# A change to a kernel

A Trainium2 kernel in Tile for eight cores. Each change is traced through the code before it is run; then its result is given, and at the end why.

## The inputs

From the reference program:

~~~python
D_MODEL = 1024
BATCH = 1
SEQ = 2048
DEPTH = 1
MIX_WIDTH = D_MODEL
GLA_WIDTH = MIX_WIDTH // 2
GLA_HEADS = 4
GLA_DV = GLA_WIDTH // GLA_HEADS
GLA_DK = GLA_DV // 2
GLA_KEY_WIDTH = GLA_HEADS * GLA_DK
GATE_RANK = 16
GATE_TAU = 16.0
CHUNK = 64
FNET_WIDTH = MIX_WIDTH - GLA_WIDTH
FNET_GROUPS = 4
FNET_GDIM = FNET_WIDTH // FNET_GROUPS
LN_EPS = 1e-5
RMS_EPS = 1e-6
DEEPNORM_ALPHA = (2.0 * DEPTH) ** 0.25
DEEPNORM_BETA = (8.0 * DEPTH) ** -0.25
_SPLITS = [GLA_KEY_WIDTH,
           GLA_KEY_WIDTH,
           GLA_WIDTH,
           GATE_RANK,
           GATE_RANK,
           GLA_WIDTH,
           FNET_WIDTH,
           FNET_WIDTH]
IN_WIDTH = sum(_SPLITS)
_OFFSETS = list(np.cumsum(_SPLITS)[:-1])
kernel_name = "hybrid_gla_fnet_deepnorm_encoder"
_drawn_inputs = setup_float32
def setup_float32(seed: int = 0) -> dict:
    key = jax.random.key(0)
    ks = jax.random.split(key, 12)
    x = jax.random.normal(ks[0], (BATCH, SEQ, D_MODEL), jnp.float32)
    w_in = jax.random.normal(ks[1], (DEPTH, D_MODEL, IN_WIDTH), jnp.float32) * D_MODEL ** -0.5
    v0, v1 = 2 * GLA_KEY_WIDTH, 2 * GLA_KEY_WIDTH + GLA_WIDTH
    w_in = w_in.at[:, :, v0:v1].multiply(DEEPNORM_BETA)
    w_gate_up_fwd = jax.random.normal(ks[2], (DEPTH, GATE_RANK, GLA_KEY_WIDTH), jnp.float32) * GATE_RANK ** -0.5
    b_gate_fwd = jax.random.normal(ks[3], (DEPTH, GLA_KEY_WIDTH), jnp.float32) * 0.1
    w_gate_up_bwd = jax.random.normal(ks[4], (DEPTH, GATE_RANK, GLA_KEY_WIDTH), jnp.float32) * GATE_RANK ** -0.5
    b_gate_bwd = jax.random.normal(ks[5], (DEPTH, GLA_KEY_WIDTH), jnp.float32) * 0.1
    gla_norm_g = 1.0 + 0.02 * jax.random.normal(ks[6], (DEPTH, GLA_WIDTH), jnp.float32)
    w_fnet = jax.random.normal(ks[7], (DEPTH, FNET_GROUPS, FNET_GDIM, FNET_GDIM), jnp.float32) * FNET_GDIM ** -0.5
    w_out = jax.random.normal(ks[8], (DEPTH, MIX_WIDTH, D_MODEL), jnp.float32) * (MIX_WIDTH ** -0.5 * DEEPNORM_BETA)
    ln_g = 1.0 + 0.02 * jax.random.normal(ks[9], (DEPTH, D_MODEL), jnp.float32)
    ln_b = 0.02 * jax.random.normal(ks[10], (DEPTH, D_MODEL), jnp.float32)
    return {"x": x, "w_in": w_in, "w_gate_up_fwd": w_gate_up_fwd, "b_gate_fwd": b_gate_fwd,
            "w_gate_up_bwd": w_gate_up_bwd, "b_gate_bwd": b_gate_bwd, "gla_norm_g": gla_norm_g,
            "w_fnet": w_fnet, "w_out": w_out, "ln_g": ln_g, "ln_b": ln_b}
def setup_float32(seed=0):
    import zlib
    import numpy as np
    out = dict(_drawn_inputs(seed))
    spreads = {}
    factors = {'w_gate_up_fwd': 4.062,
     'b_gate_fwd': 8.0,
     'w_gate_up_bwd': 3.977,
     'b_gate_bwd': 8.0,
     'gla_norm_g': 8.0,
     'ln_g': 2.85,
     'ln_b': 2.921}
    for name, (base, spread) in spreads.items():
        noise = np.random.default_rng([zlib.crc32(name.encode()), seed]).standard_normal(out[name].shape)
        drawn = base * np.exp(spread * noise) if base else spread * noise
        out[name] = __import__('jax').numpy.asarray(drawn.astype(out[name].dtype))
    for name, factor in factors.items():
        out[name] = (out[name] * factor).astype(out[name].dtype)
    return out
def setup_inputs():
    return {k: jnp.asarray(v).astype(jnp.bfloat16) for k, v in setup_float32(0).items()}
~~~

## The kernel

This version passes the check below.

~~~python
import numpy as np
import ml_dtypes
import concourse.bass as bass
from concourse import mybir
from concourse.replica_groups import get_cc_xor_peer_info
BF = mybir.dt.bfloat16
F32 = mybir.dt.float32
AF = mybir.ActivationFunctionType
ALU = mybir.AluOpType
NPBF = ml_dtypes.bfloat16
S, D = 2048, 1024
GROUPS = [list(range(8))]
ALPHA = 2.0 ** 0.25
KN = 129
def input_shard_spec():
    return {}
def _shared_consts():
    r = np.arange(128)
    i_ = np.eye(128)
    s, t = r[:, None], r[None, :]
    f = -1.0 / 16.0
    parts = {
        "I": i_,
        "ON": np.stack([r >= 0, r <= 63, r >= 64], 1) * f,
        "TF": np.concatenate([(s <= t) * 1.0 - (s <= 63), (s > t) * 1.0], 1) * f,
        "TB": np.concatenate([(s >= t) * 1.0 - (s >= 64), (s < t) * 1.0], 1) * f,
        "MF": (s < t) * 1.0 + 2.0 * (s == t),
        "MB": (s > t) * 1.0,
        "CC": np.cos(2 * np.pi * s * t / 128),
        "SC": np.sin(2 * np.pi * s * t / 128),
        "O1": np.full((128, 128), 1.0 / 128),
    }
    off, o = {}, 0
    for k, v in parts.items():
        off[k] = o
        o += v.shape[1]
    return np.concatenate(list(parts.values()), 1).astype(NPBF), off
def _core_tables():
    n = np.arange(1024) + 0.5
    tabs = []
    for c in range(8):
        k = np.arange(KN) + 128 * c
        th = 2 * np.pi * n[:, None] * k[None, :] / S
        cs = np.cos(th).reshape(8, 128, KN).transpose(1, 0, 2)
        sn = np.sin(th).reshape(8, 128, KN).transpose(1, 0, 2)
        al = np.cos(np.pi * k / S)[None].repeat(128, 0)
        be = np.sin(np.pi * k / S)[None].repeat(128, 0)
        tabs.append(np.concatenate([cs.reshape(128, -1), sn.reshape(128, -1), al, be, be, -al], 1))
    return np.stack(tabs).astype(NPBF)
def kernel(tc, ins, outs):
    nc = tc.nc
    x, w_in, w_out = ins["x"], ins["w_in"], ins["w_out"]
    out = outs[0]
    cst_np, co = _shared_consts()
    ctab_np = _core_tables()
    cst_d = nc.inline_tensor(cst_np, name="cst_tab")
    ctab_d = nc.inline_tensor(ctab_np, name="core_tab")
    pid = nc.sync.partition_id()
    NCST = cst_np.shape[1]
    NTAB = ctab_np.shape[2]
    PE, ACT, DVE, POOL = (getattr(mybir.EngineType, n) for n in ("PE", "Activation", "DVE", "Pool"))
    with tc.sbuf_pool(name="sb", bufs=1) as sb, tc.psum_pool(name="pp", bufs=8) as pp, tc.manual_schedule(engines={PE, ACT, DVE}):
        def ps(shape, dtype=F32):
            return pp.tile(shape, dtype, tag="ps", name="ps")
        def T(shape, dtype=BF, name=None):
            return sb.tile(shape, dtype, name=name)
        ident = T([128, 128], name="ident")
        cst = T([128, NCST], name="cst")
        xab = T([128, 2, D], name="xab")
        wvg = T([128, 8, 544], name="wvg")
        wbig = T([128, 4, 8, 512], name="wbig")
        wqk, wu, wzg, wzf = (wbig[:, i] for i in range(4))
        wo = T([128, 8, D], name="wo")
        w2 = T([33, 512], name="w2")
        wf = T([128, 512], name="wf")
        tab = T([128, NTAB], name="tab")
        lng = T([128, D], name="lng")
        lnb = T([128, D], name="lnb")
        gg = T([128, 4], name="gg")
        def win(c0, c1, a0=0, a1=8):
            return w_in[0, a0 * 128:a1 * 128, c0:c1].rearrange("(a p) c -> p a c", p=128)
        warm = T([128, 512], name="warm")
        nc.vector.memset(warm[:], 0.0)
        nc.vector.memset(w2[:], 0.0)
        nc.scalar.dma_start(out=ident[:], in_=cst_d[:, 0:128])
        nc.scalar.dma_start(out=wvg[:, 0:2], in_=win(512, 1056, 0, 2))
        nc.scalar.dma_start(out=w2[0:16, 0:256], in_=ins["w_gate_up_fwd"][0, :, :])
        nc.scalar.dma_start(out=w2[16:32, 256:512], in_=ins["w_gate_up_bwd"][0, :, :])
        nc.scalar.dma_start(out=w2[32:33, 0:256], in_=ins["b_gate_fwd"][0:1, :])
        nc.scalar.dma_start(out=w2[32:33, 256:512], in_=ins["b_gate_bwd"][0:1, :])
        nc.sync.dma_start(out=xab[:, 0, :], in_=x[0, bass.ds(pid * 128, 128), :])
        nc.sync.dma_start(out=xab[:, 1, :], in_=x[0, bass.ds(pid * (-128) + 1920, 128), :])
        nc.sync.dma_start(out=wvg[:, 2:5], in_=win(512, 1056, 2, 5))
        nc.sync.dma_start(out=wvg[:, 5:8], in_=win(512, 1056, 5, 8))
        nc.sync.dma_start(out=wqk[:, :, 256:512], in_=win(256, 512))
        nc.sync.dma_start(out=cst[:], in_=cst_d[:, :])
        nc.sync.dma_start(out=wu, in_=win(1568, 2080))
        nc.sync.dma_start(out=wqk[:, :, 0:256], in_=win(0, 256))
        nc.sync.dma_start(out=wzg, in_=win(1056, 1568))
        nc.sync.dma_start(out=wzf, in_=win(2080, 2592))
        def load_after(prod, dst, src):
            ld = nc.sync.dma_start(out=dst, in_=src)
            tc.add_manual_dep(ld.ins, prod.ins.name, mybir.DependencyInfo(mybir.DependencyClass.Sync, mybir.DependencyReason.DATA), reason="load")
        def C(name, lo=0, n=128):
            return cst[:, co[name] + lo: co[name] + lo + n]
        eps_r = T([128, 1], F32, name="eps_r")
        eps_l = T([128, 1], F32, name="eps_l")
        nc.vector.memset(eps_r[:], 1e-6)
        nc.vector.memset(eps_l[:], 1e-5 / ALPHA ** 2)
        gT = T([33, 256], name="gT")
        nc.vector.memset(gT[32:33, :], 1.0)
        nc.scalar.preload_act_table_set("natural_log_exp_and_others")
        mm = nc.tensor.matmul
        pw = ps([128, 512])
        def keep_warm(k, n=512):
            for _ in range(k):
                mm(pw[:, 0:n], lhsT=warm[:, 0:128], rhs=warm[:, 0:n], start=True, stop=True)
        keep_warm(10)
        xT = T([128, 8, 256], name="xT")
        for t in range(2):
            p = ps([128, 8, 128], BF)
            ts = slice(t * 128, (t + 1) * 128)
            for d in range(8):
                nc.tensor.transpose(p[:, d, :], xab[:, t, d * 128:(d + 1) * 128], ident[:])
            nc.vector.tensor_copy(xT[:, 0:5, ts], p[:, 0:5])
            nc.scalar.copy(xT[:, 5:8, ts], p[:, 5:8])
            keep_warm(1)
        xTr = T([128, 8, 128], name="xTr")
        nc.gpsimd.tensor_copy(xTr[:], xT[:, :, 255:127:-1])
        keep_warm(1)
        pg = ps([32, 256])
        pv = [ps([128, 512]) for _ in range(2)]
        L, v = [None, None], [None, None]
        def decay():
            p, y = [], []
            for t in range(2):
                p.append(ps([128, 512]))
                mm(p[t][:], lhsT=gT[:, t * 128:(t + 1) * 128], rhs=w2[:], start=True, stop=True)
            for t in range(2):
                y.append(sb.tile([128, 512], F32, name="gy", tag="f512", bufs=2))
                nc.vector.tensor_scalar(y[t][:], p[t][:], -40.0, None, op0=ALU.max)
                nc.scalar.activation(y[t][:], y[t][:], AF.Exp, scale=-1.0)
                nc.scalar.activation(y[t][:], y[t][:], AF.Ln, bias=1.0)
            for t in range(2):
                L[t] = T([128, 512], name=f"L{t}")
                nc.vector.scalar_tensor_tensor(L[t][:], p[t][:], -1.0, y[t][:], op0=ALU.mult, op1=ALU.max)
        def vpart(t, d0, d1):
            for d in range(d0, d1):
                mm(pv[t][:], lhsT=xT[:, d, t * 128:(t + 1) * 128], rhs=wvg[:, d, 0:512], start=d == 0, stop=d == 7)
        def gpart(d0, d1):
            for d in range(d0, d1):
                mm(pg[:], lhsT=wvg[:, d, 512:544], rhs=xT[:, d, :], start=d == 0, stop=d == 7)
        vpart(0, 0, 2)
        gpart(0, 2)
        vpart(1, 0, 2)
        gpart(2, 5)
        vpart(0, 2, 5)
        vpart(1, 2, 5)
        gpart(5, 8)
        nc.vector.tensor_copy(gT[0:32, :], pg[:])
        vpart(0, 5, 8)
        decay()
        vpart(1, 5, 8)
        for t in range(2):
            v[t] = T([128, 512], name=f"v{t}")
            nc.scalar.copy(v[t][:], pv[t][:])
        def projT(w, c0):
            p = ps([128, 2, 256])
            for j in range(2):
                for d in range(8):
                    mm(p[:, j, :], lhsT=w[:, d, c0 + j * 128:c0 + (j + 1) * 128], rhs=xT[:, d, :], start=d == 0, stop=d == 7)
            return p
        qT = T([128, 2, 2, 128], name="qT")
        kT = T([128, 2, 2, 128], name="kT")
        p = projT(wqk, 256)
        nc.vector.tensor_copy(kT[:].rearrange("p a t i -> p a (t i)"), p[:])
        send = T([128, 8, 2, 66], name="send")
        s5 = send[:].rearrange("p (e h) s f -> p e h s f", h=2)
        ens, kds = [], []
        pA = ps([128, 512])
        def upart(d0, d1):
            for d in range(d0, d1):
                mm(pA[:], lhsT=xT[:, d, 0:128], rhs=wu[:, d, :], start=d == 0, stop=d == 7)
        for t in range(2):
            if t == 1:
                upart(0, 2)
            p = ps([128, 512])
            mm(p[:, 0:256], lhsT=C("TF", 128), rhs=L[t][:, 0:256], start=True, stop=True)
            mm(p[:, 256:512], lhsT=C("TB", 128), rhs=L[t][:, 256:512], start=True, stop=True)
            en = sb.tile([128, 2, 256], BF, name="en", tag="en", bufs=2)
            nc.scalar.activation(en[:].rearrange("p a b -> p (a b)"), p[:], AF.Exp)
            ens.append(en)
        pt = ps([128, 2, 4, 2])
        for dr in range(2):
            for a in range(2):
                for t in range(2):
                    s = t if dr == 0 else 1 - t
                    mm(pt[:, :, dr * 2 + a, s], lhsT=L[t][:, dr * 256 + a * 128:dr * 256 + (a + 1) * 128],
                       rhs=C("ON", 0, 3)[:, 0:3:2] if dr else C("ON", 0, 2), start=True, stop=True)
        decm = T([128, 2, 4, 2], F32, name="decm")
        nc.scalar.activation(decm[:], pt[:], AF.Exp)
        dec = decm[:, 0]
        pk = ps([128, 2, 2, 128], BF)
        for t in range(2):
            for a in range(2):
                nc.tensor.transpose(pk[:, t, a, :], kT[:, a, t, :], ident[:])
        for t in range(2):
            kd = sb.tile([128, 2, 256], BF, name="kd", tag="kd", bufs=2)
            nc.vector.tensor_tensor(kd[:], pk[:, t].rearrange("p a i -> p (a i)").unsqueeze(1).broadcast_to([128, 2, 256]), ens[t][:], op=ALU.mult)
            kds.append(kd)
        for vh in range(2):
            nc.vector.tensor_copy(s5[:, :, vh, :, 64], dec)
            nc.vector.tensor_tensor(s5[:, :, vh, :, 65], dec, s5[:, :, vh, :, 64], op=ALU.subtract)
        upart(2, 7)
        for t in range(2):
            p = ps([128, 2, 4, 64])
            for dr in range(2):
                for h in range(4):
                    r0 = 64 * (h % 2)
                    mm(p[r0:r0 + 64, dr, 2 * (h // 2):2 * (h // 2) + 2, :].rearrange("p a f -> p (a f)"), lhsT=kds[t][:, dr, h * 64:(h + 1) * 64],
                       rhs=v[t][:, h * 128:(h + 1) * 128], start=True, stop=True)
            nc.vector.tensor_copy(send[:, 0:4, t, 0:64], p[:, 0])
            last = nc.scalar.copy(send[:, 4:8, 1 - t, 0:64], p[:, 1])
        recv = T([128, 8, 2, 66], name="recv")
        with tc.collective(replica_groups=GROUPS, shared_outs=[recv[:]], sems=1) as cc:
            inc = cc.remote_dma_broadcast_einops(recv[:].rearrange("p r s f -> p r (s f)"), send[:].rearrange("p r s f -> p r (s f)"),
                                                 remote_sem=cc.sems[0], rearrange="R P S F -> S P R F")
            cc.wait_inc(cc.sems[0], inc, acquire=[recv[:]])
        load_after(last, wf[:].rearrange("p (g d) -> p g d", g=4), ins["w_fnet"][0].rearrange("g c d -> c g d"))
        load_after(last, gg[:], ins["gla_norm_g"][0, :].rearrange("(h p) -> p h", p=128))
        load_after(last, tab[:], ctab_d[bass.ds(pid, 1), :, :].rearrange("o p f -> p (o f)"))
        upart(7, 8)
        ua = T([128, 512], F32, name="ua")
        nc.scalar.copy(ua[:], pA[:])
        pB = ps([128, 512])
        for d in range(8):
            mm(pB[:], lhsT=xTr[:, d, :], rhs=wu[:, d, :], start=d == 0, stop=d == 7)
        umine = T([128, 1024], name="umine")
        nc.vector.tensor_tensor(umine[:, 0:512], ua[:], pB[:], op=ALU.add)
        nc.vector.tensor_tensor(umine[:, 512:1024], ua[:], pB[:], op=ALU.subtract)
        uall = T([128, 8, 1024], name="uall")
        with tc.collective(replica_groups=GROUPS, shared_outs=[uall[:]], sems=1) as cc:
            inc = cc.remote_dma_broadcast_einops(uall[:], umine[:], remote_sem=cc.sems[0], repeat="R p f -> S p R f")
            cc.wait_inc(cc.sems[0], inc, acquire=[uall[:]])
        mb = T([128, 128], mybir.dt.uint16, name="mb")
        nc.gpsimd.tensor_copy(mb[:], C("MB"))
        ggb = T([128, 4, 128], name="ggb")
        nc.vector.tensor_scalar(ggb[:], gg[:].unsqueeze(2).broadcast_to([128, 4, 128]), 1.0 / ALPHA, None, op0=ALU.mult)
        ab = tab[:, 16 * KN:20 * KN].rearrange("p (w a k) -> p w a k", w=2, a=2)
        def silu(w, t):
            ts = slice(t * 128, (t + 1) * 128)
            p = ps([128, 4, 128])
            for j in range(4):
                for d in range(8):
                    mm(p[:, j, :], lhsT=w[:, d, j * 128:(j + 1) * 128], rhs=xT[:, d, ts], start=d == 0, stop=d == 7)
            s = sb.tile([128, 4, 128], BF, name="sz", tag="sz", bufs=4)
            nc.scalar.activation(s[:], p[:], AF.Silu)
            return s
        def gate_mul(t, s):
            nc.vector.tensor_tensor(s[:], s[:], ggb[:], op=ALU.mult)
        dsum = T([128, 8, 2], F32, name="dsum")
        st = T([128, 16, 64], F32, name="st")
        back = T([128, 8, 2, 64], name="back")
        nc.vector.memset(st[:, 0, :], 0.0)
        nc.vector.tensor_tensor(dsum[:], recv[:, :, :, 64], recv[:, :, :, 65], op=ALU.add)
        order = [(r, 0) for r in range(8)] + [(r, 1) for r in range(7, -1, -1)]
        def step(i):
            r, s = order[i]
            nc.vector.scalar_tensor_tensor(st[:, i + 1, :], st[:, i, :], dsum[:, r, s:s + 1], recv[:, r, s, 0:64], op0=ALU.mult, op1=ALU.add)
            if i == 6:
                nc.gpsimd.tensor_copy(back[:, :, 0, :], st[:, 0:8, :])
        for i in range(3):
            step(i)
        p = projT(wqk, 0)
        nc.vector.tensor_scalar(qT[:].rearrange("p a t i -> p a (t i)"), p[:], 0.125, None, op0=ALU.mult)
        Adiag, qS, qms, kms, factors, qs_ops = [None, None], [], [], [], [], []
        for dr in range(2):
            ex = T([128, 2, 2, 128], name=f"ex{dr}")
            nx = T([128, 2, 2, 128], name=f"nx{dr}")
            p = ps([128, 2, 2, 128])
            for t in range(2):
                for a in range(2):
                    mm(p[:, t, a, :], lhsT=L[t][:, dr * 256 + a * 128:dr * 256 + (a + 1) * 128],
                       rhs=C("TB" if dr else "TF"), start=True, stop=True)
            nc.scalar.activation(ex[:], p[:], AF.Exp)
            nc.scalar.activation(nx[:], p[:], AF.Exp, scale=-1.0)
            qm = T([128, 2, 2, 128], name=f"qm{dr}")
            km = T([128, 2, 2, 128], name=f"km{dr}")
            qs = T([128, 2, 2, 128], name=f"qs{dr}")
            for t in range(2):
                factors.append((qm[:, t], qT[:, :, t, :], ex[:, t]))
                factors.append((km[:, t], kT[:, :, t, :], nx[:, t]))
            qs_ops.append((dr, qs, qm))
            qS.append(qs)
            qms.append(qm)
            kms.append(km)
        for i, (o, f0, f1) in enumerate(factors):
            nc.vector.tensor_tensor(o, f0, f1, op=ALU.mult)
            step(i + 3)
        mask_f = C("MF").unsqueeze(1).broadcast_to([128, 4, 128])
        mask_b = mb[:].unsqueeze(1).broadcast_to([128, 4, 128])
        def scores(dr):
            pj = [ps([128, 4, 128]) for _ in range(2)]
            for t in range(2):
                for a in range(2):
                    for j in range(2):
                        r = slice(64 * j, 64 * j + 64)
                        mm(pj[j][:, t * 2 + a, :], lhsT=kms[dr][r, t, a, :], rhs=qms[dr][r, t, a, :], start=True, stop=True)
            for j in range(2):
                if dr == 0:
                    Adiag[j] = T([128, 4, 128], name=f"A{j}")
                    ins_ = nc.vector.tensor_tensor(Adiag[j][:], pj[j][:], mask_f, op=ALU.mult)
                else:
                    ins_ = nc.vector.copy_predicated(Adiag[j][:], mask_b, pj[j][:])
            return ins_
        nc.scalar.preload_act_table_set("silu_and_others")
        szgA = silu(wzg, 0)
        for i in range(11, 15):
            step(i)
        last = nc.vector.tensor_copy(back[:, :, 1, :], st[:, 15:7:-1, :])
        Sin = T([128, 2, 8, 64], name="Sin")
        with tc.collective(replica_groups=GROUPS, shared_outs=[Sin[:]], sems=1) as cc:
            inc = cc.remote_dma_broadcast_einops(Sin[:], back[:], remote_sem=cc.sems[0], rearrange="R P S s F -> S P s R F")
            cc.wait_inc(cc.sems[0], inc, acquire=[Sin[:]])
        last = scores(0)
        wov = w_out[0].rearrange("(a p) d -> p a d", p=128)
        load_after(last, wo[:, 0:4], wov[:, 0:4])
        load_after(last, wo[:, 4:8], wov[:, 4:8])
        load_after(last, lng[:], ins["ln_g"][0, :].partition_broadcast(128))
        load_after(last, lnb[:], ins["ln_b"][0, :].partition_broadcast(128))
        szgB = silu(wzg, 1)
        scores(1)
        for dr, qs, qm in qs_ops:
            for t in range(2):
                for a in range(2):
                    s = t if dr == 0 else 1 - t
                    nc.vector.tensor_scalar(qs[:, t, a, :], qm[:, t, a, :], decm[:, 1, dr * 2 + a, s:s + 1], None, op0=ALU.mult)
        gate_mul(0, szgA)
        gate_mul(1, szgB)
        szfA = silu(wzf, 0)
        m1 = T([128, 512], name="m1")
        m2 = T([128, 512], name="m2")
        nm2 = T([128, 512], name="nm2")
        mscale = 1.0 / (512 * ALPHA)
        p = ps([128, 512])
        mm(p[:], lhsT=C("CC"), rhs=wf[:], start=True, stop=True)
        nc.scalar.activation(m1[:], p[:], AF.Copy, scale=mscale)
        p = ps([128, 512])
        mm(p[:], lhsT=C("SC"), rhs=wf[:], start=True, stop=True)
        nc.scalar.activation(m2[:], p[:], AF.Copy, scale=mscale)
        nc.scalar.activation(nm2[:], p[:], AF.Copy, scale=-mscale)
        nc.scalar.preload_act_table_set("natural_log_exp_and_others")
        mix = T([128, 8, 256], name="mix")
        dv = tab[:, 0:16 * KN].rearrange("p (e a k) -> p e a k", e=2, a=8)
        rt = T([128, 4, 2, KN], name="rt")
        o2s, poss = [], []
        def attend(t):
            o2 = sb.tile([128, 2, 256], BF, name="o2", tag="o2", bufs=2)
            pos = [ps([128, 2, 128]) for _ in range(2)]
            for j in range(2):
                for a in range(2):
                    h = 2 * a + j
                    mm(pos[j][:, a, :], lhsT=v[t][:, h * 128:(h + 1) * 128], rhs=Adiag[j][:, t * 2 + a, :], start=a == 0, stop=False)
            for a in range(2):
                for dr in range(2):
                    s = t if dr == 0 else 1 - t
                    for j in range(2):
                        r = slice(64 * j, 64 * j + 64)
                        mm(pos[j][:, a, :], lhsT=Sin[r, s, dr * 4 + a * 2:dr * 4 + a * 2 + 2, :].rearrange("p h f -> p (h f)"),
                           rhs=qS[dr][r, t, a, :], start=False, stop=a == 1 and dr == 1)
            for j in range(2):
                nc.scalar.activation(o2[:, j], pos[j][:].rearrange("p a i -> p (a i)"), AF.Square)
            o2s.append(o2)
            poss.append(pos)
        def rms(t, szg):
            pm = ps([128, 2, 2, 128])
            mm(pm[:].rearrange("p j a i -> p (j a i)"), lhsT=C("O1"), rhs=o2s[t][:].rearrange("p j f -> p (j f)"), start=True, stop=True)
            rr = sb.tile([128, 2, 2, 128], F32, name="rr", tag="f512", bufs=2)
            nc.scalar.activation(rr[:], pm[:], AF.Ln, bias=eps_r[:])
            nc.scalar.activation(rr[:], rr[:], AF.Exp, scale=-0.5)
            o = T([128, 4, 128], name=f"on{t}")
            for j in range(2):
                nc.vector.tensor_tensor(o[:, j:4:2, :], poss[t][j][:], rr[:, j], op=ALU.mult)
            nc.vector.tensor_tensor(mix[:, 0:4, t * 128:(t + 1) * 128], o[:], szg[:], op=ALU.mult)
        def dft(g):
            p = ps([128, 2, KN])
            for e in range(2):
                for a in range(8):
                    mm(p[:, e, :], lhsT=uall[:, a, e * 512 + g * 128:e * 512 + (g + 1) * 128], rhs=dv[:, e, a, :], start=a == 0, stop=a == 7)
            for w in range(2):
                tt = sb.tile([128, 2, KN], F32, name="tt", tag="tt", bufs=2)
                nc.vector.tensor_tensor(tt[:], p[:], ab[:, w], op=ALU.mult)
                nc.vector.tensor_tensor(rt[:, g, w], tt[:, 0], tt[:, 1], op=ALU.add)
        def fnet(t):
            p2 = ps([128, 4, 128])
            sl = slice(0, 128) if t == 0 else slice(128, 0, -1)
            for g in range(4):
                c = slice(g * 128, (g + 1) * 128)
                mm(p2[:, g, :], lhsT=m1[:, c], rhs=rt[:, g, 0, sl], start=True, stop=False)
                mm(p2[:, g, :], lhsT=(m2 if t == 0 else nm2)[:, c], rhs=rt[:, g, 1, sl], start=False, stop=True)
            return p2
        def fnet_mix(t, p2, szf):
            nc.vector.tensor_tensor(mix[:, 4:8, t * 128:(t + 1) * 128], p2[:], szf[:], op=ALU.mult)
        dft(0)
        attend(0)
        dft(1)
        rms(0, szgA)
        attend(1)
        dft(2)
        rms(1, szgB)
        dft(3)
        res = T([128, 2, D], name="res")
        rall = [wbig[:, 0:2].rearrange("p w a c -> p (w a c)").rearrange("p (r d) -> p r d", r=8), uall[:]]
        masks = [get_cc_xor_peer_info(r, r).peer_dma_mask for r in range(8)]
        total = sum(bin(m).count("1") for m in masks[1:])
        def out_res(t):
            ph = [ps([128, 512]) for _ in range(2)]
            for n in range(2):
                mm(ph[n][:], lhsT=ident[:], rhs=xab[:, t, n * 512:(n + 1) * 512], start=True, stop=False)
            return ph
        def out_gla(t, ph):
            for n in range(2):
                for e in range(4):
                    mm(ph[n][:], lhsT=mix[:, e, t * 128:(t + 1) * 128], rhs=wo[:, e, n * 512:(n + 1) * 512], start=False, stop=False)
        def finish_tile(cc, t, ph):
            stt = sb.tile([128, 2, 6], F32, name="stt", tag="stt", bufs=2)
            for n in range(2):
                hs = slice(n * 512, (n + 1) * 512)
                for e in (4, 5, 6, 7):
                    mm(ph[n][:], lhsT=mix[:, e, t * 128:(t + 1) * 128], rhs=wo[:, e, hs], start=False, stop=e == 7)
                nc.vector.bn_stats(stt[:, n, :], ph[n][:])
            mv = sb.tile([128, 2], F32, name="mv", tag="mv", bufs=2)
            nc.vector.bn_aggr(mv[:], stt[:].rearrange("p a b -> p (a b)"))
            rs = sb.tile([128, 1], F32, name="rs", tag="rs", bufs=2)
            nc.scalar.activation(rs[:], mv[:, 1:2], AF.Ln, bias=eps_l[:])
            nc.scalar.activation(rs[:], rs[:], AF.Exp, scale=-0.5)
            if t == 0:
                nc.scalar.preload_act_table_set("silu_and_others")
            nb = sb.tile([128, 1], F32, name="nb", tag="nb", bufs=2)
            hn = sb.tile([128, 512], F32, name="hn", tag="hn", bufs=2)
            hb = sb.tile([128, 512], BF, name="hb", tag="hb", bufs=2)
            nc.vector.scalar_tensor_tensor(hn[:], ph[0][:], mv[:, 0:1], lng[:, 0:512], op0=ALU.subtract, op1=ALU.mult)
            nc.vector.scalar_tensor_tensor(res[:, t, 0:256], hn[:, 0:256], rs[:], lnb[:, 0:256], op0=ALU.mult, op1=ALU.add)
            nc.vector.tensor_scalar(nb[:], mv[:, 0:1], rs[:], -1.0, op0=ALU.mult, op1=ALU.mult)
            nc.scalar.activation(hb[:], ph[1][:], AF.Identity, scale=rs[:], bias=nb[:])
            for n, hs in enumerate((slice(0, 256), slice(256, 512), slice(512, D))):
                if n == 1:
                    nc.vector.scalar_tensor_tensor(res[:, t, hs], hn[:, hs], rs[:], lnb[:, hs], op0=ALU.mult, op1=ALU.add)
                if n == 2:
                    nc.vector.tensor_tensor(hb[:], hb[:], lng[:, hs], op=ALU.mult)
                    nc.vector.tensor_tensor(res[:, t, hs], hb[:], lnb[:, hs], op=ALU.add)
                sem = cc.sems[3 * t + n]
                rest = slice(1, 8) if t == 0 else slice(0, 7)
                own = 0 if t == 0 else 7
                for arm in tc.SwitchCoreId([POOL], n=128):
                    r = arm.logical % 8
                    if r == 0:
                        cc.wait_entry_barrier(synchronizes=[rall[t][:, :, hs]])
                        cc.wait_inc(sem, total, acquire=[rall[t][:, rest, hs]])
                    else:
                        peer = get_cc_xor_peer_info(arm.logical, r)
                        cc.remote_dma(rall[t][:, r if t == 0 else 7 - r, hs], res[:, t, hs], remote_sem=sem, pid=peer.peer_pid,
                                      routing_id=peer.peer_routing_id, dma_engine_mask=peer.peer_dma_mask)
                with tc.If(pid == 0):
                    ov = out[0, t * 1024:(t + 1) * 1024, hs].rearrange("(r p) d -> p r d", p=128)
                    nc.sync.dma_start(out=ov[:, own], in_=res[:, t, hs])
                    nc.sync.dma_start(out=ov[:, rest], in_=rall[t][:, rest, hs])
        with tc.collective(replica_groups=GROUPS, shared_outs=rall, sems=6) as cc:
            phA = out_res(0)
            out_gla(0, phA)
            pA = fnet(0)
            fnet_mix(0, pA, szfA)
            pB = fnet(1)
            phB = out_res(1)
            finish_tile(cc, 0, phA)
            szfB = silu(wzf, 1)
            fnet_mix(1, pB, szfB)
            nc.scalar.preload_act_table_set("natural_log_exp_and_others")
            out_gla(1, phB)
            finish_tile(cc, 1, phB)
~~~

## The check

Each version is built for the chip and then run in the instruction-level simulator with its race detector on. The run must end, and the outputs must be finite and agree with the reference within bounds. A version can fail by a data race, a semaphore race, a deadlock, NaN or inf, wrong values, a read of memory that it has not written, or a refusal by the build. The simulator fills memory that was never written with NaN and refuses most reads of bytes that still belong to an earlier tile. Tile gives a tile its slot at its first write; tiles of one tag take their slots in the order in which the code first writes them, while other ready work may be reordered; a deadlock over slots is found when the kernel is built.

## Change 1, to the kernel above

~~~diff
--- before.py
+++ after.py
@@ -59,7 +59,7 @@
     NCST = cst_np.shape[1]
     NTAB = ctab_np.shape[2]
     PE, ACT, DVE, POOL = (getattr(mybir.EngineType, n) for n in ("PE", "Activation", "DVE", "Pool"))
-    with tc.sbuf_pool(name="sb", bufs=1) as sb, tc.psum_pool(name="pp", bufs=8) as pp, tc.manual_schedule(engines={PE, ACT, DVE}):
+    with tc.sbuf_pool(name="sb", bufs=1) as sb, tc.psum_pool(name="pp", bufs=6) as pp, tc.psum_pool(name="pr", bufs=2) as pr, tc.manual_schedule(engines={PE, ACT, DVE}):
         def ps(shape, dtype=F32):
             return pp.tile(shape, dtype, tag="ps", name="ps")
         def T(shape, dtype=BF, name=None):
@@ -71,7 +71,7 @@
         wbig = T([128, 4, 8, 512], name="wbig")
         wqk, wu, wzg, wzf = (wbig[:, i] for i in range(4))
         wo = T([128, 8, D], name="wo")
-        w2 = T([33, 512], name="w2")
+        w2 = T([128, 512], name="w2")
         wf = T([128, 512], name="wf")
         tab = T([128, NTAB], name="tab")
         lng = T([128, D], name="lng")
@@ -84,14 +84,14 @@
         nc.vector.memset(w2[:], 0.0)
         nc.scalar.dma_start(out=ident[:], in_=cst_d[:, 0:128])
         nc.scalar.dma_start(out=wvg[:, 0:2], in_=win(512, 1056, 0, 2))
-        nc.scalar.dma_start(out=w2[0:16, 0:256], in_=ins["w_gate_up_fwd"][0, :, :])
-        nc.scalar.dma_start(out=w2[16:32, 256:512], in_=ins["w_gate_up_bwd"][0, :, :])
-        nc.scalar.dma_start(out=w2[32:33, 0:256], in_=ins["b_gate_fwd"][0:1, :])
-        nc.scalar.dma_start(out=w2[32:33, 256:512], in_=ins["b_gate_bwd"][0:1, :])
         nc.sync.dma_start(out=xab[:, 0, :], in_=x[0, bass.ds(pid * 128, 128), :])
         nc.sync.dma_start(out=xab[:, 1, :], in_=x[0, bass.ds(pid * (-128) + 1920, 128), :])
         nc.sync.dma_start(out=wvg[:, 2:5], in_=win(512, 1056, 2, 5))
         nc.sync.dma_start(out=wvg[:, 5:8], in_=win(512, 1056, 5, 8))
+        nc.sync.dma_start(out=w2[96:112, 0:256], in_=ins["w_gate_up_fwd"][0, :, :])
+        nc.sync.dma_start(out=w2[112:128, 256:512], in_=ins["w_gate_up_bwd"][0, :, :])
+        nc.sync.dma_start(out=w2[0:1, 0:256], in_=ins["b_gate_fwd"][0:1, :])
+        nc.sync.dma_start(out=w2[0:1, 256:512], in_=ins["b_gate_bwd"][0:1, :])
         nc.sync.dma_start(out=wqk[:, :, 256:512], in_=win(256, 512))
         nc.sync.dma_start(out=cst[:], in_=cst_d[:, :])
         nc.sync.dma_start(out=wu, in_=win(1568, 2080))
@@ -104,17 +104,21 @@
         def C(name, lo=0, n=128):
             return cst[:, co[name] + lo: co[name] + lo + n]
         eps_r = T([128, 1], F32, name="eps_r")
-        eps_l = T([128, 1], F32, name="eps_l")
+        mhalf = T([128, 1], F32, name="mhalf")
         nc.vector.memset(eps_r[:], 1e-6)
-        nc.vector.memset(eps_l[:], 1e-5 / ALPHA ** 2)
-        gT = T([33, 256], name="gT")
-        nc.vector.memset(gT[32:33, :], 1.0)
+        nc.vector.memset(mhalf[:], -0.5)
+        gT = T([128, 256], name="gT")
+        nc.vector.memset(gT[0:64, :], 1.0)
         nc.scalar.preload_act_table_set("natural_log_exp_and_others")
         mm = nc.tensor.matmul
         pw = ps([128, 512])
         def keep_warm(k, n=512):
             for _ in range(k):
                 mm(pw[:, 0:n], lhsT=warm[:, 0:128], rhs=warm[:, 0:n], start=True, stop=True)
+        def out_res(t, ph):
+            for n in range(2):
+                mm(ph[n][:], lhsT=ident[:], rhs=xab[:, t, n * 512:(n + 1) * 512], start=True, stop=False)
+            return ph
         keep_warm(10)
         xT = T([128, 8, 256], name="xT")
         for t in range(2):
@@ -124,11 +128,13 @@
                 nc.tensor.transpose(p[:, d, :], xab[:, t, d * 128:(d + 1) * 128], ident[:])
             nc.vector.tensor_copy(xT[:, 0:5, ts], p[:, 0:5])
             nc.scalar.copy(xT[:, 5:8, ts], p[:, 5:8])
-            keep_warm(1)
-        xTr = T([128, 8, 128], name="xTr")
-        nc.gpsimd.tensor_copy(xTr[:], xT[:, :, 255:127:-1])
-        keep_warm(1)
-        pg = ps([32, 256])
+            if t == 0:
+                phA = out_res(0, [pr.tile([128, 512], F32, tag="pr", name="pr") for _ in range(2)])
+        xE = T([128, 8, 128], name="xE")
+        xO = T([128, 8, 128], name="xO")
+        nc.vector.tensor_tensor(xE[:], xT[:, :, 0:128], xT[:, :, 255:127:-1], op=ALU.add)
+        nc.vector.tensor_tensor(xO[:], xT[:, :, 0:128], xT[:, :, 255:127:-1], op=ALU.subtract)
+        pg = ps([128, 256])
         pv = [ps([128, 512]) for _ in range(2)]
         L, v = [None, None], [None, None]
         def decay():
@@ -142,6 +148,8 @@
                 nc.scalar.activation(y[t][:], y[t][:], AF.Exp, scale=-1.0)
                 nc.scalar.activation(y[t][:], y[t][:], AF.Ln, bias=1.0)
             for t in range(2):
+                if t == 1:
+                    nc.vector.tensor_copy(v[1][:], pv[1][:])
                 L[t] = T([128, 512], name=f"L{t}")
                 nc.vector.scalar_tensor_tensor(L[t][:], p[t][:], -1.0, y[t][:], op0=ALU.mult, op1=ALU.max)
         def vpart(t, d0, d1):
@@ -149,7 +157,7 @@
                 mm(pv[t][:], lhsT=xT[:, d, t * 128:(t + 1) * 128], rhs=wvg[:, d, 0:512], start=d == 0, stop=d == 7)
         def gpart(d0, d1):
             for d in range(d0, d1):
-                mm(pg[:], lhsT=wvg[:, d, 512:544], rhs=xT[:, d, :], start=d == 0, stop=d == 7)
+                mm(pg[:], lhsT=wvg[:, d, 416:544], rhs=xT[:, d, :], start=d == 0, stop=d == 7)
         vpart(0, 0, 2)
         gpart(0, 2)
         vpart(1, 0, 2)
@@ -157,13 +165,13 @@
         vpart(0, 2, 5)
         vpart(1, 2, 5)
         gpart(5, 8)
-        nc.vector.tensor_copy(gT[0:32, :], pg[:])
+        nc.vector.tensor_copy(gT[64:128, :], pg[64:128, :])
         vpart(0, 5, 8)
+        vpart(1, 5, 8)
+        for t in range(2):
+            v[t] = T([128, 512], name=f"v{t}")
+        nc.scalar.copy(v[0][:], pv[0][:])
         decay()
-        vpart(1, 5, 8)
-        for t in range(2):
-            v[t] = T([128, 512], name=f"v{t}")
-            nc.scalar.copy(v[t][:], pv[t][:])
         def projT(w, c0):
             p = ps([128, 2, 256])
             for j in range(2):
@@ -173,17 +181,18 @@
         qT = T([128, 2, 2, 128], name="qT")
         kT = T([128, 2, 2, 128], name="kT")
         p = projT(wqk, 256)
-        nc.vector.tensor_copy(kT[:].rearrange("p a t i -> p a (t i)"), p[:])
+        nc.scalar.copy(kT[:, 0].rearrange("p t i -> p (t i)"), p[:, 0])
+        nc.vector.tensor_copy(kT[:, 1].rearrange("p t i -> p (t i)"), p[:, 1])
         send = T([128, 8, 2, 66], name="send")
         s5 = send[:].rearrange("p (e h) s f -> p e h s f", h=2)
         ens, kds = [], []
-        pA = ps([128, 512])
-        def upart(d0, d1):
+        pE = ps([128, 512])
+        def upart(p, xs, d0, d1):
             for d in range(d0, d1):
-                mm(pA[:], lhsT=xT[:, d, 0:128], rhs=wu[:, d, :], start=d == 0, stop=d == 7)
+                mm(p[:], lhsT=xs[:, d, :], rhs=wu[:, d, :], start=d == 0, stop=d == 7)
         for t in range(2):
             if t == 1:
-                upart(0, 2)
+                upart(pE, xE, 0, 2)
             p = ps([128, 512])
             mm(p[:, 0:256], lhsT=C("TF", 128), rhs=L[t][:, 0:256], start=True, stop=True)
             mm(p[:, 256:512], lhsT=C("TB", 128), rhs=L[t][:, 256:512], start=True, stop=True)
@@ -211,7 +220,7 @@
         for vh in range(2):
             nc.vector.tensor_copy(s5[:, :, vh, :, 64], dec)
             nc.vector.tensor_tensor(s5[:, :, vh, :, 65], dec, s5[:, :, vh, :, 64], op=ALU.subtract)
-        upart(2, 7)
+        upart(pE, xE, 2, 7)
         for t in range(2):
             p = ps([128, 2, 4, 64])
             for dr in range(2):
@@ -222,30 +231,28 @@
             nc.vector.tensor_copy(send[:, 0:4, t, 0:64], p[:, 0])
             last = nc.scalar.copy(send[:, 4:8, 1 - t, 0:64], p[:, 1])
         recv = T([128, 8, 2, 66], name="recv")
-        with tc.collective(replica_groups=GROUPS, shared_outs=[recv[:]], sems=1) as cc:
-            inc = cc.remote_dma_broadcast_einops(recv[:].rearrange("p r s f -> p r (s f)"), send[:].rearrange("p r s f -> p r (s f)"),
-                                                 remote_sem=cc.sems[0], rearrange="R P S F -> S P R F")
-            cc.wait_inc(cc.sems[0], inc, acquire=[recv[:]])
+        uall = T([128, 8, 1024], name="uall")
+        Sin = T([128, 2, 8, 64], name="Sin")
+        exchange = tc.collective(replica_groups=GROUPS, shared_outs=[recv[:], uall[:], Sin[:]], sems=3)
+        cc = exchange.__enter__()
+        inc = cc.remote_dma_broadcast_einops(recv[:].rearrange("p r s f -> p r (s f)"), send[:].rearrange("p r s f -> p r (s f)"),
+                                             remote_sem=cc.sems[0], rearrange="R P S F -> S P R F")
+        cc.wait_inc(cc.sems[0], inc, acquire=[recv[:]])
         load_after(last, wf[:].rearrange("p (g d) -> p g d", g=4), ins["w_fnet"][0].rearrange("g c d -> c g d"))
         load_after(last, gg[:], ins["gla_norm_g"][0, :].rearrange("(h p) -> p h", p=128))
-        load_after(last, tab[:], ctab_d[bass.ds(pid, 1), :, :].rearrange("o p f -> p (o f)"))
-        upart(7, 8)
-        ua = T([128, 512], F32, name="ua")
-        nc.scalar.copy(ua[:], pA[:])
-        pB = ps([128, 512])
-        for d in range(8):
-            mm(pB[:], lhsT=xTr[:, d, :], rhs=wu[:, d, :], start=d == 0, stop=d == 7)
         umine = T([128, 1024], name="umine")
-        nc.vector.tensor_tensor(umine[:, 0:512], ua[:], pB[:], op=ALU.add)
-        nc.vector.tensor_tensor(umine[:, 512:1024], ua[:], pB[:], op=ALU.subtract)
-        uall = T([128, 8, 1024], name="uall")
-        with tc.collective(replica_groups=GROUPS, shared_outs=[uall[:]], sems=1) as cc:
-            inc = cc.remote_dma_broadcast_einops(uall[:], umine[:], remote_sem=cc.sems[0], repeat="R p f -> S p R f")
-            cc.wait_inc(cc.sems[0], inc, acquire=[uall[:]])
+        upart(pE, xE, 7, 8)
+        nc.scalar.copy(umine[:, 0:512], pE[:])
+        pO = ps([128, 512])
+        upart(pO, xO, 0, 8)
+        nc.vector.tensor_copy(umine[:, 512:768], pO[:, 0:256])
+        last = nc.scalar.copy(umine[:, 768:1024], pO[:, 256:512])
+        inc = cc.remote_dma_broadcast_einops(uall[:], umine[:], remote_sem=cc.sems[1], repeat="R p f -> S p R f")
+        cc.wait_inc(cc.sems[1], inc, acquire=[uall[:]])
         mb = T([128, 128], mybir.dt.uint16, name="mb")
         nc.gpsimd.tensor_copy(mb[:], C("MB"))
         ggb = T([128, 4, 128], name="ggb")
-        nc.vector.tensor_scalar(ggb[:], gg[:].unsqueeze(2).broadcast_to([128, 4, 128]), 1.0 / ALPHA, None, op0=ALU.mult)
+        nc.gpsimd.tensor_scalar(ggb[:], gg[:].unsqueeze(2).broadcast_to([128, 4, 128]), 1.0 / ALPHA, None, op0=ALU.mult)
         ab = tab[:, 16 * KN:20 * KN].rearrange("p (w a k) -> p w a k", w=2, a=2)
         def silu(w, t):
             ts = slice(t * 128, (t + 1) * 128)
@@ -257,7 +264,7 @@
             nc.scalar.activation(s[:], p[:], AF.Silu)
             return s
         def gate_mul(t, s):
-            nc.vector.tensor_tensor(s[:], s[:], ggb[:], op=ALU.mult)
+            nc.gpsimd.tensor_tensor(s[:], s[:], ggb[:], op=ALU.mult)
         dsum = T([128, 8, 2], F32, name="dsum")
         st = T([128, 16, 64], F32, name="st")
         back = T([128, 8, 2, 64], name="back")
@@ -269,6 +276,7 @@
             nc.vector.scalar_tensor_tensor(st[:, i + 1, :], st[:, i, :], dsum[:, r, s:s + 1], recv[:, r, s, 0:64], op0=ALU.mult, op1=ALU.add)
             if i == 6:
                 nc.gpsimd.tensor_copy(back[:, :, 0, :], st[:, 0:8, :])
+        load_after(last, tab[:], ctab_d[bass.ds(pid, 1), :, :].rearrange("o p f -> p (o f)"))
         for i in range(3):
             step(i)
         p = projT(wqk, 0)
@@ -318,17 +326,16 @@
         for i in range(11, 15):
             step(i)
         last = nc.vector.tensor_copy(back[:, :, 1, :], st[:, 15:7:-1, :])
-        Sin = T([128, 2, 8, 64], name="Sin")
-        with tc.collective(replica_groups=GROUPS, shared_outs=[Sin[:]], sems=1) as cc:
-            inc = cc.remote_dma_broadcast_einops(Sin[:], back[:], remote_sem=cc.sems[0], rearrange="R P S s F -> S P s R F")
-            cc.wait_inc(cc.sems[0], inc, acquire=[Sin[:]])
+        inc = cc.remote_dma_broadcast_einops(Sin[:], back[:], remote_sem=cc.sems[2], rearrange="R P S s F -> S P s R F")
+        cc.wait_inc(cc.sems[2], inc, acquire=[Sin[:]])
+        exchange.__exit__(None, None, None)
+        szgB = silu(wzg, 1)
         last = scores(0)
         wov = w_out[0].rearrange("(a p) d -> p a d", p=128)
         load_after(last, wo[:, 0:4], wov[:, 0:4])
         load_after(last, wo[:, 4:8], wov[:, 4:8])
         load_after(last, lng[:], ins["ln_g"][0, :].partition_broadcast(128))
         load_after(last, lnb[:], ins["ln_b"][0, :].partition_broadcast(128))
-        szgB = silu(wzg, 1)
         scores(1)
         for dr, qs, qm in qs_ops:
             for t in range(2):
@@ -349,27 +356,26 @@
         mm(p[:], lhsT=C("SC"), rhs=wf[:], start=True, stop=True)
         nc.scalar.activation(m2[:], p[:], AF.Copy, scale=mscale)
         nc.scalar.activation(nm2[:], p[:], AF.Copy, scale=-mscale)
-        nc.scalar.preload_act_table_set("natural_log_exp_and_others")
         mix = T([128, 8, 256], name="mix")
         dv = tab[:, 0:16 * KN].rearrange("p (e a k) -> p e a k", e=2, a=8)
         rt = T([128, 4, 2, KN], name="rt")
         o2s, poss = [], []
         def attend(t):
             o2 = sb.tile([128, 2, 256], BF, name="o2", tag="o2", bufs=2)
-            pos = [ps([128, 2, 128]) for _ in range(2)]
+            po = ps([128, 2, 2, 128])
+            pos = [po[:, j] for j in range(2)]
             for j in range(2):
                 for a in range(2):
                     h = 2 * a + j
-                    mm(pos[j][:, a, :], lhsT=v[t][:, h * 128:(h + 1) * 128], rhs=Adiag[j][:, t * 2 + a, :], start=a == 0, stop=False)
+                    mm(po[:, j, a, :], lhsT=v[t][:, h * 128:(h + 1) * 128], rhs=Adiag[j][:, t * 2 + a, :], start=j == 0 and a == 0, stop=False)
             for a in range(2):
                 for dr in range(2):
                     s = t if dr == 0 else 1 - t
                     for j in range(2):
                         r = slice(64 * j, 64 * j + 64)
-                        mm(pos[j][:, a, :], lhsT=Sin[r, s, dr * 4 + a * 2:dr * 4 + a * 2 + 2, :].rearrange("p h f -> p (h f)"),
-                           rhs=qS[dr][r, t, a, :], start=False, stop=a == 1 and dr == 1)
-            for j in range(2):
-                nc.scalar.activation(o2[:, j], pos[j][:].rearrange("p a i -> p (a i)"), AF.Square)
+                        mm(po[:, j, a, :], lhsT=Sin[r, s, dr * 4 + a * 2:dr * 4 + a * 2 + 2, :].rearrange("p h f -> p (h f)"),
+                           rhs=qS[dr][r, t, a, :], start=False, stop=a == 1 and dr == 1 and j == 1)
+            nc.scalar.activation(o2[:].rearrange("p j f -> p (j f)"), po[:].rearrange("p j a i -> p (j a i)"), AF.Square)
             o2s.append(o2)
             poss.append(pos)
         def rms(t, szg):
@@ -380,7 +386,7 @@
             nc.scalar.activation(rr[:], rr[:], AF.Exp, scale=-0.5)
             o = T([128, 4, 128], name=f"on{t}")
             for j in range(2):
-                nc.vector.tensor_tensor(o[:, j:4:2, :], poss[t][j][:], rr[:, j], op=ALU.mult)
+                nc.vector.tensor_tensor(o[:, j:4:2, :], poss[t][j], rr[:, j], op=ALU.mult)
             nc.vector.tensor_tensor(mix[:, 0:4, t * 128:(t + 1) * 128], o[:], szg[:], op=ALU.mult)
         def dft(g):
             p = ps([128, 2, KN])
@@ -403,21 +409,18 @@
             nc.vector.tensor_tensor(mix[:, 4:8, t * 128:(t + 1) * 128], p2[:], szf[:], op=ALU.mult)
         dft(0)
         attend(0)
+        nc.scalar.preload_act_table_set("natural_log_exp_and_others")
         dft(1)
         rms(0, szgA)
         attend(1)
         dft(2)
         rms(1, szgB)
+        nc.scalar.preload_act_table_set("silu_and_others")
         dft(3)
         res = T([128, 2, D], name="res")
         rall = [wbig[:, 0:2].rearrange("p w a c -> p (w a c)").rearrange("p (r d) -> p r d", r=8), uall[:]]
         masks = [get_cc_xor_peer_info(r, r).peer_dma_mask for r in range(8)]
         total = sum(bin(m).count("1") for m in masks[1:])
-        def out_res(t):
-            ph = [ps([128, 512]) for _ in range(2)]
-            for n in range(2):
-                mm(ph[n][:], lhsT=ident[:], rhs=xab[:, t, n * 512:(n + 1) * 512], start=True, stop=False)
-            return ph
         def out_gla(t, ph):
             for n in range(2):
                 for e in range(4):
@@ -432,19 +435,18 @@
             mv = sb.tile([128, 2], F32, name="mv", tag="mv", bufs=2)
             nc.vector.bn_aggr(mv[:], stt[:].rearrange("p a b -> p (a b)"))
             rs = sb.tile([128, 1], F32, name="rs", tag="rs", bufs=2)
-            nc.scalar.activation(rs[:], mv[:, 1:2], AF.Ln, bias=eps_l[:])
-            nc.scalar.activation(rs[:], rs[:], AF.Exp, scale=-0.5)
-            if t == 0:
-                nc.scalar.preload_act_table_set("silu_and_others")
+            nm = sb.tile([128, 1], F32, name="nm", tag="nm", bufs=2)
+            nc.scalar.activation(nm[:], mv[:, 0:1], AF.Copy, scale=-1.0)
+            nc.gpsimd.tensor_scalar(rs[:], mv[:, 1:2], 1e-5 / ALPHA ** 2, None, op0=ALU.add)
+            nc.gpsimd.tensor_tensor(rs[:], rs[:], mhalf[:], op=ALU.pow)
             nb = sb.tile([128, 1], F32, name="nb", tag="nb", bufs=2)
             hn = sb.tile([128, 512], F32, name="hn", tag="hn", bufs=2)
             hb = sb.tile([128, 512], BF, name="hb", tag="hb", bufs=2)
-            nc.vector.scalar_tensor_tensor(hn[:], ph[0][:], mv[:, 0:1], lng[:, 0:512], op0=ALU.subtract, op1=ALU.mult)
-            nc.vector.scalar_tensor_tensor(res[:, t, 0:256], hn[:, 0:256], rs[:], lnb[:, 0:256], op0=ALU.mult, op1=ALU.add)
-            nc.vector.tensor_scalar(nb[:], mv[:, 0:1], rs[:], -1.0, op0=ALU.mult, op1=ALU.mult)
+            nc.scalar.activation(nb[:], nm[:], AF.Copy, scale=rs[:])
             nc.scalar.activation(hb[:], ph[1][:], AF.Identity, scale=rs[:], bias=nb[:])
             for n, hs in enumerate((slice(0, 256), slice(256, 512), slice(512, D))):
-                if n == 1:
+                if n < 2:
+                    nc.vector.scalar_tensor_tensor(hn[:, hs], ph[0][:, hs], mv[:, 0:1], lng[:, hs], op0=ALU.subtract, op1=ALU.mult)
                     nc.vector.scalar_tensor_tensor(res[:, t, hs], hn[:, hs], rs[:], lnb[:, hs], op0=ALU.mult, op1=ALU.add)
                 if n == 2:
                     nc.vector.tensor_tensor(hb[:], hb[:], lng[:, hs], op=ALU.mult)
@@ -459,22 +461,22 @@
                         cc.wait_inc(sem, total, acquire=[rall[t][:, rest, hs]])
                     else:
                         peer = get_cc_xor_peer_info(arm.logical, r)
-                        cc.remote_dma(rall[t][:, r if t == 0 else 7 - r, hs], res[:, t, hs], remote_sem=sem, pid=peer.peer_pid,
+                        cc.remote_dma(rall[t][:, r if t == 0 else 7 - r, hs], res[:, t, hs], remote_sem=sem, local_sem=cc.sems[6], pid=peer.peer_pid,
                                       routing_id=peer.peer_routing_id, dma_engine_mask=peer.peer_dma_mask)
+                        if t == 1 and n == 2:
+                            cc.wait_inc(cc.sems[6], 6 * bin(peer.peer_dma_mask).count("1"), acquire_for_writing=[res[:]], block_collective=True)
                 with tc.If(pid == 0):
                     ov = out[0, t * 1024:(t + 1) * 1024, hs].rearrange("(r p) d -> p r d", p=128)
                     nc.sync.dma_start(out=ov[:, own], in_=res[:, t, hs])
                     nc.sync.dma_start(out=ov[:, rest], in_=rall[t][:, rest, hs])
-        with tc.collective(replica_groups=GROUPS, shared_outs=rall, sems=6) as cc:
-            phA = out_res(0)
+        with tc.collective(replica_groups=GROUPS, shared_outs=rall, sems=7) as cc:
             out_gla(0, phA)
             pA = fnet(0)
             fnet_mix(0, pA, szfA)
             pB = fnet(1)
-            phB = out_res(1)
+            phB = out_res(1, [ps([128, 512]) for _ in range(2)])
             finish_tile(cc, 0, phA)
             szfB = silu(wzf, 1)
             fnet_mix(1, pB, szfB)
-            nc.scalar.preload_act_table_set("natural_log_exp_and_others")
             out_gla(1, phB)
             finish_tile(cc, 1, phB)
~~~

### Trace

1. The diff in order.
 - Pools: `pp` goes from 8 to 6 banks and `pr` with 2 banks is added.
 - `w2` and `gT` grow to 128 rows, and the loads of `w2` move to the sync queue.
 - `eps_l` becomes `mhalf`. `out_res(0)` moves into the transpose loop, into `pr` banks.
 - `xTr` becomes `xE`/`xO`. `pg` is [128, 256], from `wvg[:, d, 416:544]`.
 - The `v` copies are split between ACT and DVE, and the `kT` copy likewise.
 - Three collectives become one `exchange` with 3 semaphores. `tab` is loaded later. `ggb` and `gate_mul` move to gpsimd.
 - `szgB` moves before `scores(0)`.
 - `attend` packs two PSUM tiles into one, `po`. The table preloads move.
 - `finish_tile` computes `rs` on gpsimd and `nb` on ACT. `local_sem=cc.sems[6]` and a wait on it are added.

2. Gate path. Do the widened rows stay defined and correct? Columns 416:544 put the 32 gate columns 512..543 on output rows 96..127. Rows 64..95 of `gT` receive finite v products, and `w2` rows 64..95 are zero from `nc.vector.memset(w2[:], 0.0)`. `gT[0:64]` is 1.0, and only row 0 of `w2` holds a bias, with rows 1..63 zero. `w2[96:112]` and `w2[112:128]` match the forward and backward columns. All 128 rows have a writer, and the sum equals the old one.

3. Slots, 6 in `pp`. First writes are `pw`, two transposes, `pv0`, `pg`, `pv1`: six. The two `decay` tiles take the slots of `pw` and the first transpose, whose readers are already issued. `projT` takes the second transpose's slot, the first `en` tile and `pE` those of `pg` and `pv0`, and the second `en` tile that of the first `decay` tile. At the tail, `pA`, `pB`, two `phB` banks and the `szfB` tile make five, while `phA` is in `pr`. No cycle over slots forms.

4. `phA` is opened with `start=True, stop=False` early and continued by `out_gla` with `start=False`. Could another `start=True` clear its bits? Both of its banks belong to tag `pr`, which has no other tiles, so no other group touches them.

5. `xE`/`xO`: the sum and difference are rounded to bf16, then multiplied by `wu`. The old code formed `ua+pB` and `ua-pB` from the same two products. By linearity `pE` and `pO` hold those two values, with a rounding of the size of the inputs' own. `upart(pE, xE, 0, 2)`, `2, 7` and `7, 8` cover d = 0..7 with start at 0 and stop at 7.

6. `v` and `kT`. `v[t]` is bound for both t before `decay()`, and `vpart(1, 5, 8)` precedes the DVE copy of `pv[1]`. The `kT` halves are read by ACT and DVE from one bank. Tile serialises two different engines on one bank within a tensor, so that suspicion closes.

7. `exchange`. Each transfer has its own semaphore, 0, 1 or 2, and each wait names the matching `inc`. `back` depends on `recv`, and the third send follows both. Every core sends before it waits for the same transfer, so the printed lines give no circular wait. `uall` and `Sin` have no earlier readers.

8. `attend`, old form: `pos = [ps([128, 2, 128]) for _ in range(2)]`, one bank for each j. New form: `po = ps([128, 2, 2, 128])`, 512 fp32 per partition, exactly 2 KiB, one bank. Are the bits right? The first matmul, j=0 a=0, clears the whole bank; (0,1), (1,0), (1,1) find clear bits and overwrite, and later matmuls add. Values are correct under the flag rule.

9. Same place: which rows of the array write that bank? The second loop has `r = slice(64 * j, 64 * j + 64)`, `lhsT=Sin[r, ...]`, `rhs=qS[dr][r, t, a, :]`. First trip a=0, dr=0: j=0 contracts partitions 0..63 (row tile 0) into `po[:, 0, 0, :]`; next, j=1 contracts partitions 64..127 (row tile 64) into `po[:, 1, 0, :]`. Both outputs cover all 128 partitions, so all four quadrants, of the same bank. Middle trip a=0, dr=1 and last trip a=1, dr=1 repeat the pair, each 128 columns wide.

10. Does anything order j=0's write against j=1's? Both are TensorE instructions with disjoint columns, and no other engine sits between them. The Trainium skill's TensorEngine page says matmuls in different row groups run concurrently, about 4 ns apart at start. Its PSUM page says different row tiles cannot access one PSUM bank at the same time, that software must keep them apart, and that two such writes into one bank and quadrant raise the collision error at 4 or more fp32 columns. Tile gives two TensorE instructions queue order only, which is not enough across row tiles. Disjoint columns do not help, because the conflict goes by bank and quadrant.

11. Does the kernel do this elsewhere? `scores` uses `pj[j]`, one bank per row tile. The `send` matmuls contract all 128 rows and differ in column tile only. The old `attend` used a bank per j. So only the packed `po` puts two row tiles into one bank, eight such matmuls per call.

12. The rest. `rs` and `mhalf` are SBUF operands on gpsimd, each written before it is read; the Trainium skill does not say whether `pow` is legal there. `nm` and `nb` are written before use, and nb equals -mean·rs. Each non-zero core issues 6 transfers on `sems[6]` to one peer, and its one wait asks for 6 times that peer's engine count, the same unit that `total` uses. `Silu`, `Copy` and `Identity` run after the silu preload, and `Ln`/`Exp` inside `rms` after the other one.

13. Weighing: slots, gate rows, the exchange semaphores and the local wait close. The one fault that follows from printed lines is the pair of concurrent row-tile writes into `po`'s bank in `attend(0)`, met on every schedule because PE order is fixed. The forecast is a PSUM bank conflict reported as a data race; the unconfirmed gpsimd `pow` is a lesser risk.

Verdict before the run: it fails with a data race (chance of passing: 12 in 100).

### Result

The version failed with a data race.

~~~text
concourse.bass_interp.WorkerRaceCondition: Worker process crashed during simulation: 1 (exit code 1), 3 (exit code 1), 4 (exit code 1), 5 (exit code 1), 8 (exit code 1)
Worker 1 raised bass_rust.PsumBankConflict: PSUM bank conflict (core 0): PE WRITE(ps_608) and the earlier PE WRITE(ps_608) both use PSUM bank 1, partitions 0-31, and nothing orders them: the earlier instruction is PE instruction #554 and engine PE is only synchronized with PE instructions through #508. PSUM collision: two Tensor Engine matmuls from different row tiles (stationary operands at SBUF partitions 0 and 64, tiling mode 64x128) write the same PSUM bank quadrant (partitions 0-127 and 0-127) without ordering. The PE array runs different row tiles of one tiling mode concurrently; on trn2 [cut]
Prior Instruction I-613 :  PE Matmult wait:S[DVE_88]>=57 out=[dt.float32@ps_608_set:[[512, 128], [1, 128]]] in=[dt.bfloat16@qs0_389_set:[[512, 64], [1, 128]], dt.bfloat16@Sin_323_set:[[1024, 64], [1, 128]]] start_tensor_calc=False stop_tensor_calc=False tile_size=(64, 128) tile_position=(0, 0) ldweights=False  layer=timed_kernel
Current Instruction I-614 :  PE Matmult out=[dt.float32@ps_608_set+256:[[512, 128], [1, 128]]] in=[dt.bfloat16@qs0_389_set+32768:[[512, 64], [1, 128]], dt.bfloat16@Sin_323_set+65536:[[1024, 64], [1, 128]]] start_tensor_calc=False stop_tensor_calc=False tile_size=(64, 128) tile_position=(64, 0) ldweights=False  layer=timed_kernel
Prior Instruction Traceback:
File "kernel.py", line 411, in kernel
attend(0)
File "kernel.py", line 376, in attend
mm(po[:, j, a, :], lhsT=Sin[r, s, dr * 4 + a * 2:dr * 4 + a * 2 + 2, :].rearrange("p h f -> p (h f)"),
~~~

## Trying a fix

Steps 9 and 10 found this. The message's I-613 and I-614 are the first `Sin` pair, at tile positions (0, 0) and (64, 0), writing `ps_608` and `ps_608+256` in bank 1. Each `j` needs its own bank, as `scores` already has with `pj`.

~~~diff
--- before.py
+++ after.py
@@ -363,10 +363,9 @@
         def attend(t):
             o2 = sb.tile([128, 2, 256], BF, name="o2", tag="o2", bufs=2)
-            po = ps([128, 2, 2, 128])
-            pos = [po[:, j] for j in range(2)]
+            pos = [ps([128, 2, 128]) for _ in range(2)]
             for j in range(2):
                 for a in range(2):
                     h = 2 * a + j
-                    mm(po[:, j, a, :], lhsT=v[t][:, h * 128:(h + 1) * 128], rhs=Adiag[j][:, t * 2 + a, :], start=j == 0 and a == 0, stop=False)
+                    mm(pos[j][:, a, :], lhsT=v[t][:, h * 128:(h + 1) * 128], rhs=Adiag[j][:, t * 2 + a, :], start=a == 0, stop=False)
             for a in range(2):
                 for dr in range(2):
@@ -374,7 +373,8 @@
                     for j in range(2):
                         r = slice(64 * j, 64 * j + 64)
-                        mm(po[:, j, a, :], lhsT=Sin[r, s, dr * 4 + a * 2:dr * 4 + a * 2 + 2, :].rearrange("p h f -> p (h f)"),
-                           rhs=qS[dr][r, t, a, :], start=False, stop=a == 1 and dr == 1 and j == 1)
-            nc.scalar.activation(o2[:].rearrange("p j f -> p (j f)"), po[:].rearrange("p j a i -> p (j a i)"), AF.Square)
+                        mm(pos[j][:, a, :], lhsT=Sin[r, s, dr * 4 + a * 2:dr * 4 + a * 2 + 2, :].rearrange("p h f -> p (h f)"),
+                           rhs=qS[dr][r, t, a, :], start=False, stop=a == 1 and dr == 1)
+            for j in range(2):
+                nc.scalar.activation(o2[:, j], pos[j][:].rearrange("p a i -> p (a i)"), AF.Square)
             o2s.append(o2)
             poss.append(pos)
@@ -387,5 +387,5 @@
             o = T([128, 4, 128], name=f"on{t}")
             for j in range(2):
-                nc.vector.tensor_tensor(o[:, j:4:2, :], poss[t][j], rr[:, j], op=ALU.mult)
+                nc.vector.tensor_tensor(o[:, j:4:2, :], poss[t][j][:], rr[:, j], op=ALU.mult)
             nc.vector.tensor_tensor(mix[:, 0:4, t * 128:(t + 1) * 128], o[:], szg[:], op=ALU.mult)
         def dft(g):
~~~

Of the `Sin` matmuls, row tile 0 now writes only `pos[0]` and row tile 64 only `pos[1]`, and two live tiles never share a bank. The six `pp` slots suffice: two `pos`, one `dft` tile and one `pm` make four, and the tail needs five. What remains is code that the crash hid: `ALU.pow` on gpsimd, the `AF.Copy` with a tensor scale, and the `sems[6]` wait. That weighs moderately. Chance of passing: 80 in 100.

The patched version passed the check.

The pass confirms that a bank for each `j` removes the conflict, and that `ALU.pow` on gpsimd, the `AF.Copy` with a tensor scale and the `sems[6]` wait pass the check; the patched version was not run on a chip. The patch cures the fault without adding order. It gives up the packed `po` and its single `Square`. Packing the two `t` of one `j` into a bank would also keep one row tile of the `Sin` matmuls to a bank.

## Why change 1 failed

The deciding rule is on the PSUM page of the Trainium skill: matmuls from different row tiles must not write one bank in one quadrant at the same time, and software has to keep them apart. Queue order on TensorE does not do that, and disjoint columns do not help. Before the change, `pos = [ps([128, 2, 128]) for _ in range(2)]` protected the same matmuls.

The fault is real on the chip: the page gives error 1004 as measured for such writes at 4 or more fp32 columns, and these have 128.

The trace in hindsight. Steps 9 and 10 decided it: they name the pair, the shared bank and the missing order before the run. Step 8's bank arithmetic and step 11's count of eight row-tile matmuls per call hold. Step 12 left open whether gpsimd accepts `pow`; the patched version keeps that line and passed, so the build and the check accept it. The patched version also leaves the gate rows, the pool sizes, the exchange semaphores and the local wait as the change wrote them, and its pass agrees with how the trace closed them.

To carry over. When a change packs PSUM tiles to save banks, check the start partitions of the stationary operands of every matmul into the merged bank: different row tiles of one tiling mode, such as those at 0 and 64, whose matmuls write one quadrant and nothing orders need separate banks even where their columns are disjoint. Packing along an index that keeps the row tile, as `t` does here, avoids it.
